# A change to a kernel

A Trainium2 kernel in Tile. Each change is traced through the code before it is run; then its result is given, and at the end why.

## The inputs

From the reference program:

~~~python
D_MODEL = 1024
BATCH = 1
SEQ = 1024
DEPTH = 2
N_MIXERS = 2
N_A_LAYERS = (DEPTH + 1) // 2
N_B_LAYERS = DEPTH // 2
CHUNK = 128
GATE_WIDTH = D_MODEL
GATE_GROUPS = 8
GATE_GROUP_DIM = GATE_WIDTH // GATE_GROUPS
WINDOW_DILATIONS = ((128, 1), (512, 4), (2048, 16))
N_DIL_GROUPS = len(WINDOW_DILATIONS)
ATT_HEADS = 8
HEAD_DIM = 64
ATT_WIDTH = ATT_HEADS * HEAD_DIM
N_BUCKETS = 32
MAX_EXACT = N_BUCKETS // 2
REL_MAX_DISTANCE = max(w for w, _ in WINDOW_DILATIONS)
D_FF = 4 * D_MODEL
EPS = 1e-6
NEG_INF = -1e30
kernel_name = "interleaved_gmlp_dilated_attention_trunk"
_drawn_inputs = setup_inputs
def setup_inputs(seed: int = 0) -> dict:
    key = jax.random.key(seed)
    ks = jax.random.split(key, 16)
    f32 = jnp.float32
    nrm = lambda k, shape, s: jax.random.normal(k, shape, f32) * s
    qkv_cols = 3 * N_DIL_GROUPS * ATT_HEADS * HEAD_DIM
    return {
        "x": jax.random.normal(ks[0], (BATCH, SEQ, D_MODEL), f32),
        "mix_norm_g": 1.0 + nrm(ks[1], (DEPTH, D_MODEL), 0.05),
        "mlp_norm_g": 1.0 + nrm(ks[2], (DEPTH, D_MODEL), 0.05),
        "final_norm_g": 1.0 + nrm(ks[3], (D_MODEL,), 0.05),
        "a_w_in": nrm(ks[4], (N_A_LAYERS, D_MODEL, 2 * GATE_WIDTH), D_MODEL ** -0.5),
        "a_ln_g": 1.0 + nrm(ks[5], (N_A_LAYERS, GATE_WIDTH), 0.05),
        "a_ln_b": nrm(ks[6], (N_A_LAYERS, GATE_WIDTH), 0.02),
        "a_w_s": nrm(ks[7], (N_A_LAYERS, GATE_GROUPS, CHUNK, CHUNK), CHUNK ** -0.5),
        "a_b_s": 1.0 + nrm(ks[8], (N_A_LAYERS, GATE_GROUPS, CHUNK), 0.1),
        "a_w_out": nrm(ks[9], (N_A_LAYERS, GATE_WIDTH, D_MODEL), GATE_WIDTH ** -0.5),
        "b_w_qkv": nrm(ks[10], (N_B_LAYERS, D_MODEL, qkv_cols), D_MODEL ** -0.5),
        "b_w_out": nrm(ks[11], (N_B_LAYERS, ATT_WIDTH, D_MODEL), ATT_WIDTH ** -0.5),
        "rel_bias": nrm(ks[12], (N_BUCKETS, N_DIL_GROUPS * ATT_HEADS), 0.5),
        "w_up": nrm(ks[13], (DEPTH, D_MODEL, D_FF), D_MODEL ** -0.5),
        "w_down": nrm(ks[14], (DEPTH, D_FF, D_MODEL), D_FF ** -0.5),
    }
def setup_inputs(seed=0):
    import zlib
    import numpy as np
    out = dict(_drawn_inputs(seed))
    spreads = {}
    factors = {'a_ln_g': 2.7, 'a_ln_b': 6.621}
    for name, (base, spread) in spreads.items():
        noise = np.random.default_rng([zlib.crc32(name.encode()), seed]).standard_normal(out[name].shape)
        drawn = base * np.exp(spread * noise) if base else spread * noise
        out[name] = __import__('jax').numpy.asarray(drawn.astype(out[name].dtype))
    for name, factor in factors.items():
        out[name] = (out[name] * factor).astype(out[name].dtype)
    return out
~~~

## The kernel

This version passes the check below. Parts that the changes do not touch are left out, as marked.

~~~python
from contextlib import ExitStack
import numpy as np
import concourse.bass as bass
import concourse.tile as tile
from concourse import mybir
from concourse._compat import with_exitstack
from concourse.masks import make_identity
F32 = mybir.dt.float32
F32R = mybir.dt.float32r
AF = mybir.ActivationFunctionType
ALU = mybir.AluOpType
PSUM = bass.MemoryType.PSUM
DRAM = bass.MemoryType.DRAM
P = 128
D = 1024
S = 1024
HALF = 512
KT = D // P
EPS = 1e-6
NEG = 1e30
BIG = 3.0e38
DIL = (1, 4, 16)
VEC = 384
def half(s):
    return slice(s * HALF, (s + 1) * HALF)
def blk(b, n=1):
    return slice(b * P, (b + n) * P)
class Event:
    def __init__(self):
        self.t = None
class Flow:
    def __init__(self):
        self.t, self.side = 0.0, []
    def add(self, gen, after=0.0):
        self.side.append([gen, (None, self.t + after)])
    def pe(self, ns):
        self.t += ns
    def ready(self, s):
        ev, at = s[1]
        if ev is None:
            return at
        return None if ev.t is None else ev.t + at
    def step(self, s):
        try:
            w = next(s[0])
            s[1] = (w[0], w[1]) if isinstance(w, tuple) else (None, self.t + w)
        except StopIteration:
            self.side.remove(s)
    def pump(self):
        while True:
            for s in self.side:
                at = self.ready(s)
                if at is not None and at <= self.t:
                    self.step(s)
                    break
            else:
                return
    def run(self, ns):
        self.t += ns
        self.pump()
    def until(self, there):
        while not there():
            at = [a for a in (self.ready(s) for s in self.side) if a is not None]
            self.t = max(self.t, min(at))
            self.pump()
    def drain(self):
        while self.side:
            at = [a for a in (self.ready(s) for s in self.side) if a is not None]
            self.t = max(self.t, min(at))
            self.pump()
ORDER = (1, 2, 0)
COL = 0.422
TRANSPOSE = 115.0
PRIO = 60
MMB = 3
NT = 11
LAT = dict(sum=2600.0, rms=2600.0, tile=1600.0, gate=8500.0, soft=4700.0, turn=4200.0, fe=1300.0, v=2000.0, qk=4000.0, merge=2600.0, out=700.0, fex=3.0, ve=1600.0)
@with_exitstack
def trunk(ctx: ExitStack, tc: tile.TileContext, xT, w_u, w_v, w_o, w_s, b_s, w_qkv, w_bo, rel,
          w_up, w_dn, w_dl, vecs, onehot, outT):
    nc = tc.nc
    flow = Flow()
    const = ctx.enter_context(tc.tile_pool(name="const", bufs=1))
    slots = ctx.enter_context(tc.tile_pool(name="slots", bufs=38))
    wpool = ctx.enter_context(tc.tile_pool(name="wpool", bufs=8))
    tpool = ctx.enter_context(tc.tile_pool(name="tpool", bufs=8))
    small = ctx.enter_context(tc.tile_pool(name="small", bufs=4))
    psm = ctx.enter_context(tc.tile_pool(name="psm", bufs=MMB, space=PSUM))
    psa = ctx.enter_context(tc.tile_pool(name="psa", bufs=8 - MMB, space=PSUM))
    dram = ctx.enter_context(tc.tile_pool(name="dram", bufs=2, space=DRAM))
    ctx.enter_context(tc.manual_schedule(engines={mybir.EngineType.PE}))
    def temp():
        return tpool.tile([P, HALF], F32, tag="t", name="t", bufs=NT)
    def spare():
        return tpool.tile([P, HALF], F32, tag="b", name="b", bufs=2)
    def rtemp():
        return tpool.tile([P, HALF], F32R, tag="t", name="tr", bufs=NT)
    def slot(shape=(P, S), dtype=F32, name="s"):
        return slots.tile(list(shape), dtype, tag="s", name=name)
    class Pair:
        def __init__(self, t):
            self.hi, self.lo = t[:, 0, :], t[:, 1, :]
        def split(self, src):
            n = src.shape[1]
            split(self.hi[:, 0:n], self.lo[:, 0:n], src)
            return self
        def both(self):
            return self.hi, self.lo
    def pair(name="y"):
        return Pair(slot((P, 2, HALF), F32R, name))
    def wpair(name="wp"):
        return Pair(wpool.tile([P, 2, HALF], F32R, tag="w", name=name))
    def raw():
        return tpool.tile([P, HALF], F32, tag="r", name="r", bufs=4)
    def load(src, t=None):
        src, n = src if isinstance(src, list) else [src], 0
        t = raw() if t is None else t
        for x in src:
            nc.sync.dma_start(t[:, n:n + x.shape[1]], x)
            n += x.shape[1]
        return t[:, 0:n]
    def mm_bank():
        return psm.tile([P, HALF], F32, tag="mm", name="mm")
    def at_bank():
        return psa.tile([P, HALF], F32, tag="at", name="at")
    def matmul(out, lhsT, rhs, passes=1, **kw):
        nc.tensor.matmul(out, lhsT, rhs, **kw)
        n = 1
        for d in rhs.shape[1:]:
            n *= d
        flow.pe(max(n, 64) * COL * passes)
    def transpose(out, src):
        nc.tensor.transpose(out, src, ident)
        flow.pe(TRANSPOSE)
    vec = const.tile([P, 7, KT], F32, name="vec")
    nc.scalar.dma_start(vec, vecs)
    ident = const.tile([P, P], F32, name="ident")
    make_identity(nc, ident)
    ones = const.tile([P, P], F32, name="ones")
    nc.vector.memset(ones, 1.0)
    scalars = small.tile([P, 2], F32, name="scalars", bufs=1)
# ... lines 142 to 144 left out
    h = [slot(name=f"h{k}") for k in range(KT)]
    def split(hi, lo, src):
        nc.scalar.activation(hi, src, AF.Copy)
        nc.vector.tensor_tensor(lo, src, hi.bitcast(F32), op=ALU.subtract)
    def weight(src, place=None):
        place = place or (lambda name: wpool.tile([P, D], F32R, tag="w", name=name))
        lo, hi = place("wlo"), place("whi")
        for i in range(2):
            split(hi[:, half(i)], lo[:, half(i)], load(src[:, half(i)]))
        return hi, lo
    def mm(bank, w, cols, x, ks=None):
        hi, lo = w
        n = len(cols)
        for k in range(n) if ks is None else ks:
            c = cols[k]
            flow.until(lambda: len(x) > k)
            matmul(bank, hi[:, c], x[k][0], start=(k == 0), stop=False)
            matmul(bank, hi[:, c], x[k][1], start=False, stop=False)
            matmul(bank, lo[:, c], x[k][0], start=False, stop=(k == n - 1))
            flow.pump()
    KCOLS = [blk(k) for k in range(KT)]
    def rsqrt(src, scale, out=None):
        n = src.shape[1]
        sd = small.tile([P, n], F32, tag="sd", name="sd")
        nc.scalar.activation(sd, src, AF.Sqrt, bias=eps, scale=scale)
        v = small.tile([P, n], F32, tag="rv", name="rv")
        nc.vector.tensor_scalar(v, src, scale, EPS, op0=ALU.mult, op1=ALU.add)
        r = small.tile([P, n], F32, tag="rr", name="rr")
        nc.vector.reciprocal(r, sd)
        a = small.tile([P, n], F32, tag="ra", name="ra")
        nc.vector.tensor_tensor(a, r, v, op=ALU.mult)
        nc.vector.scalar_tensor_tensor(a, a, -0.5, r, op0=ALU.mult, op1=ALU.mult)
        q = small.tile([P, n], F32, tag="rq", name="rq") if out is None else out
        nc.vector.scalar_tensor_tensor(q, a, 1.5, r, op0=ALU.add, op1=ALU.mult)
        return q
    class Square:
        def __init__(self, cols, two=False):
            self.cols, self.acc, self.two = cols, None, two
            self.n = cols.stop - cols.start
        def add(self, k):
            sq = temp()[:, 0:self.n]
            nc.scalar.activation(sq, h[k][:, self.cols], AF.Square)
            if k == 0:
                self.acc = sq
                self.parts = [sq]
            elif self.two and k in (1, KT - 1):
                self.parts.append(sq)
            elif self.two and k % 2:
                nc.vector.tensor_tensor(self.parts[1], self.parts[1], sq, op=ALU.add)
            elif k < KT - 1:
                nc.gpsimd.tensor_tensor(self.acc, self.acc, sq, op=ALU.add)
            elif self.n < HALF:
                self.parts.append(sq)
            else:
                nc.vector.tensor_tensor(self.acc, self.acc, sq, op=ALU.add)
        def rms(self, out=None):
            ps = at_bank()
            nb = self.n // P
            for b in range(nb):
                for i, x in enumerate(self.parts):
                    matmul(ps[:, b:b + 1], x[:, blk(b)], ones[:, 0:1], passes=2, start=(i == 0),
                           stop=(i == len(self.parts) - 1))
            with tc.high_priority(offset=PRIO):
                return rsqrt(ps[:, 0:nb], 1.0 / D, out)
    class Direct(Square):
        def __init__(self, cols):
            super().__init__(cols)
            self.parts, self.ps = [], [at_bank() for _ in range(self.n // P)]
        def add(self, k):
            sq = temp()[:, 0:self.n]
            nc.scalar.activation(sq, h[k][:, self.cols], AF.Square)
            self.parts.append(sq)
            if k > 1:
                self.sum(k - 2)
        def sum(self, k):
            for b, ps in enumerate(self.ps):
                matmul(ps[:, 0:1], self.parts[k][:, blk(b)], ones[:, 0:1], passes=2, start=k == 0, stop=k == KT - 1)
        def rms(self, out=None):
            for k in range(KT - 2, KT):
                self.sum(k)
            with tc.high_priority(offset=PRIO):
                v = temp()[:, 0:len(self.ps)]
                for b, ps in enumerate(self.ps):
                    nc.vector.tensor_copy(v[:, b:b + 1], ps[:, 0:1])
                return rsqrt(v, 1.0 / D, out)
    def spread(r):
        pb = at_bank()
        for b in range(r.shape[1]):
            transpose(pb[:, blk(b)], r[:, b:b + 1].to_broadcast([P, P]))
        return pb
    def normed(sq, gi, out):
        r = sq.rms()
        yield LAT["rms"]
        pb = spread(r)
        for k in range(KT):
            t = temp()
            nc.vector.scalar_tensor_tensor(t, h[k][:, sq.cols], vec[:, gi, k:k + 1], pb, op0=ALU.mult, op1=ALU.mult)
            hi, lo = pair().both()
            split(hi, lo, t)
            yield LAT["tile"]
            out.append((hi, lo))
    def start_norm(sq, gi):
        out = []
        flow.add(normed(sq, gi, out), LAT["sum"])
        return out
    def add_h(o, cols, ps):
        x = h[o][:, cols]
        nc.vector.tensor_tensor(x, x, ps, op=ALU.add)
    LAG = 3
    def lagged(n, load, w, cols, out, ys):
        lag = len(w)
        for s in range(2):
            b = [at_bank() if s or m >= MMB else mm_bank() for m in range(lag)]
            for k in range(len(cols)):
                for m in range(lag):
                    mm(b[m], w[m], cols, ys[s], (k,))
                    if k == len(cols) - 1:
                        out(m, s, b[m])
        for m in range(lag, n):
            both(load(m), cols, ys, lambda s, b: out(m, s, b))
    def both(w, cols, ys, out):
        for s in range(2):
            b = mm_bank()
            mm(b, w, cols, ys[s])
            out(s, b)
    SEVEN = (5, 6, 1, 7, 3, 2, 4)
    def three(bank, w, c, x, start, stop, own=slice(0, HALF), **kw):
        matmul(bank, w.hi[:, c], x.hi[:, own], start=start, stop=False, **kw)
        matmul(bank, w.hi[:, c], x.lo[:, own], start=False, stop=False, **kw)
        matmul(bank, w.lo[:, c], x.hi[:, own], start=False, stop=stop, **kw)
    def product(bank, w, xs, more=False):
        for k, x in enumerate(xs):
            three(bank, w, blk(k), x, not more and k == 0, k == len(xs) - 1, skip_group_check=True)
            flow.pump()
    def mixed():
        got = []
        def one():
            if not got:
                two = slot((P, 2, HALF), F32, "r2")
                got.extend([raw(), two[:, 1, :], raw(), two[:, 0, :]])
            return got.pop()
        return one
    class Weights:
        def __init__(self, src, own=None, place=None, late=(2, 5, 6, 7, 3)):
            self.own, self.place, self.late = own or raw, place or wpair, late
            self.w = {}
            self.r = {ij: load(src(*ij), self.own()) for ij in ((1, 0), (1, 1), (0, 0), (0, 1))}
        def __getitem__(self, p):
            return self.w[p]
        def split(self, p, src):
            self.w[p] = self.place().split(src)
        def steps(self):
            r, tt = self.r, nc.gpsimd.tensor_tensor
            self.split(4, r[1, 1])
            r3 = temp()[:, 0:r[0, 0].shape[1]]
            tt(r3, r[0, 0], r[1, 0], op=ALU.subtract)
            tt(r[1, 0], r[1, 0], r[1, 1], op=ALU.add)
            tt(r[1, 1], r[1, 0], r[0, 0], op=ALU.subtract)
            yield
            self.split(1, r[0, 0])
            tt(r[0, 0], r[0, 1], r[1, 1], op=ALU.subtract)
            yield
            src = {2: r[0, 1], 5: r[1, 0], 6: r[1, 1], 7: r3, 3: r[0, 0]}
            for p in self.late:
                self.split(p, src[p])
                yield
    FIRST = (3, 6, 2, 7, 5)
    def ahead(w):
        it = w.steps() if w else iter(())
        return lambda: next(it, None)
    def plain(src):
        w = {}
        for j in range(2):
            for i in range(2):
                w[i, j] = wpair().split(load(src(i, j)))
        return w
    def up(layer, q):
        return lambda i, j: w_up[layer, q, i, j]
    def classical(x, first, s, banks):
        for n, (j, k) in enumerate((j, k) for j in range(2) for k in range(4)):
            xs = x.blocks[j, s]
            flow.until(lambda: len(xs) > k)
            for t, b in enumerate(banks):
                three(b, first[t // 2][t % 2, j], blk(k), xs[k], n == 0, n == 7)
                flow.pump()
    class Terms:
        def __init__(self):
            self.blocks = {(j, s): [] for j in range(2) for s in range(2)}
            self.t = {1: self.blocks[0, 0], 2: self.blocks[1, 0], 3: self.blocks[1, 1], 4: [], 5: [], 6: [], 7: []}
            self.kept, self.formed = [], False
        def first(self, sq, gi):
            r = sq.rms()
            yield LAT["rms"]
            pb = spread(r)
            for k in range(KT):
                if k < 4:
                    self.kept.append(slot((P, 2, HALF), F32, "keep"))
                y = self.kept[k % 4][:, k // 4, :]
                nc.vector.scalar_tensor_tensor(y, h[k][:, sq.cols], vec[:, gi, k:k + 1], pb, op0=ALU.mult, op1=ALU.mult)
                x = pair().split(y)
                yield LAT["tile"]
                self.blocks[k // 4, 0].append(x)
                if k >= 4:
                    nc.gpsimd.tensor_tensor(y, y, self.kept[k % 4][:, 0, :], op=ALU.subtract)
        def second(self, sq, gi, then=None):
            r = sq.rms()
            yield 2 * LAT["rms"]
            pb = spread(r)
            raws = [slot((P, 2, HALF), F32, "raws") for _ in range(4)]
            for j in range(2):
                for k in range(4):
                    o, y = 4 * j + k, raws[k][:, j, :]
                    nc.vector.scalar_tensor_tensor(y, h[o][:, sq.cols], vec[:, gi, o:o + 1], pb, op0=ALU.mult, op1=ALU.mult)
                    x = pair().split(y)
                    yield LAT["tile"]
                    self.blocks[j, 1].append(x)
            if then:
                then()
            tt, sums = nc.vector.tensor_tensor, []
            for k in range(5):
                if k < 4:
                    z, y0, t1, t2 = raws[k], self.kept[k][:, 0, :], temp(), temp()
                    tt(t1, z[:, 0, :], y0, op=ALU.subtract)
                    tt(t2, z[:, 1, :], t1, op=ALU.subtract)
                    sums.append((t1, t2))
                if k:
                    for p, t in zip((5, 6), sums[k - 1]):
                        self.t[p].append(pair(f"t{p}").split(t))
                yield LAT["tile"]
            for z, y in zip(raws, self.kept):
                nc.gpsimd.tensor_tensor(y[:, 0, :], z[:, 1, :], z[:, 0, :], op=ALU.subtract)
                nc.gpsimd.tensor_tensor(y[:, 1, :], y[:, 1, :], y[:, 0, :], op=ALU.subtract)
            self.formed = True
        def rest(self):
            flow.until(lambda: self.formed)
            for k, x in enumerate(self.kept):
                t3, t4 = x[:, 0, :], x[:, 1, :]
                if k == 3:
                    t4 = temp()
                    nc.gpsimd.tensor_copy(t4, x[:, 1, :])
                self.t[7].append(pair("t3").split(t3))
                self.t[4].append(pair("t4").split(t4))
    def start_terms(sq, s, gi, terms, *then):
        flow.add((terms.second if s else terms.first)(sq, gi, *then), (1 + s) * LAT["sum"])
    vg = {}
    wsh = slot((P, 8, P), F32R, "wsh")
    wsl = slot((P, 8, P), F32R, "wsl")
    rb = slot((P, 8, P), F32, "rb")
    rsb = slot(name="rsb")
    rs = const.tile([P, 8], F32, name="rs")
    ys = [[], []]
    sq = [Square(half(0)), Square(half(1))]
    def load_x(s, k):
        nc.sync.dma_start(h[k][:, half(s)], xT[k * P:(k + 1) * P, half(s)])
    def scaled(s, k):
        x, g = h[k][:, half(s)], vec[:, 0, k:k + 1]
        hi, lo = pair().both()
        if (s, k) == (0, 0):
            nc.vector.tensor_scalar(hi, x, g, None, op0=ALU.mult)
        else:
            nc.scalar.activation(hi, x, AF.Copy, scale=g)
        nc.vector.scalar_tensor_tensor(lo, x, g, hi.bitcast(F32), op0=ALU.mult, op1=ALU.subtract)
        ys[s].append((hi, lo))
        sq[s].add(k)
    def spread_rms(s):
        pb = spread(rs[:, 4 * s:4 * s + 4])
        nc.scalar.activation(rsb[:, half(s)], pb, AF.Copy)
        yield 0
    def gate_weights():
        for i in range(2):
            wsr = temp()
            w3 = wsr.rearrange("p (g t) -> p g t", g=4)
            nc.scalar.dma_start(w3, w_s[:, 4 * i:4 * i + 4, :])
            nc.gpsimd.affine_select(w3, w3, pattern=[[0, 4], [1, P]], compare_op=ALU.is_ge, fill=0.0,
                                    base=0, channel_multiplier=-1)
            split(wsh[:, 4 * i:4 * i + 4, :], wsl[:, 4 * i:4 * i + 4, :], w3)
            bs = temp()
            nc.scalar.dma_start(bs, b_s[:, i * HALF:(i + 1) * HALF].partition_broadcast(P))
            yield 6000
            ps = at_bank()
            matmul(ps, ones, wsr, passes=4, start=True, stop=True)
            for g in range(4):
                m = 4 * i + g
                nc.vector.scalar_tensor_tensor(rb[:, m, :], ps[:, blk(g)], vec[:, 6, m:m + 1],
                                               bs[:, blk(g)], op0=ALU.mult, op1=ALU.add)
    v_done = [Event() for _ in range(8)]
    gated = [Event() for _ in range(8)]
    def spatial():
        for n in range(8):
            yield v_done[n], 600
            v = vg[n]
            st = small.tile([P, 2, 6], F32, tag="bn", name="bn")
            for i in range(2):
                nc.vector.bn_stats(st[:, i, :], v[:, i * HALF:(i + 1) * HALF])
            mv = small.tile([P, 2], F32, tag="mv", name="mv")
            nc.vector.bn_aggr(mv, st.rearrange("p a b -> p (a b)"))
            r = rsqrt(mv[:, 1:2], 1.0)
            parts = []
            for i in range(2):
                t, hi, lo = temp(), rtemp(), rtemp()
                c = slice(i * HALF, (i + 1) * HALF)
                nc.vector.tensor_scalar(t, v[:, c], mv[:, 0:1], r, op0=ALU.subtract, op1=ALU.mult)
                split(hi, lo, t)
                parts.append((hi, lo))
            yield LAT["gate"]
            for i in range(2):
                hi, lo = parts[i]
                ps = at_bank()
                for g in range(4):
                    o, m = ps[:, blk(g)], 4 * i + g
                    matmul(o, hi[:, blk(g)], wsh[:, m, :], start=True, stop=False)
                    matmul(o, hi[:, blk(g)], wsl[:, m, :], start=False, stop=False)
                    matmul(o, lo[:, blk(g)], wsh[:, m, :], start=False, stop=True)
                for g in range(4):
                    m = 4 * i + g
                    nc.vector.scalar_tensor_tensor(v[:, blk(m)], ps[:, blk(g)], vec[:, 5, m:m + 1], rb[:, m, :],
                                                   op0=ALU.mult, op1=ALU.add)
                yield 500
            gated[n].t = flow.t
    def v_out(banks, chunks):
        for n in chunks:
            for f in range(2):
                if (n, f) in banks:
                    if n not in vg:
                        vg[n] = slot(name="vg")
                    nc.scalar.activation(vg[n][:, half(f)], banks.pop((n, f)), AF.Gelu, scale=rs[:, n:n + 1])
            v_done[n].t = v_done[n].t or flow.t
    for gi, chunks in enumerate(((0, 1, 2), (3, 4, 5), (6, 7))):
        banks = {}
        for k in range(KT):
            if gi == 0:
                load_x(0, k)
            if gi == 0:
                scaled(0, k)
            w = weight(w_v[k])
            if gi == 0 and k > 5:
                load_x(1, k - 6)
            if gi == 0 and k == 7:
                flow.add(gate_weights())
            if gi == 1:
                if k < 6:
                    load_x(1, k + 2)
                if k == 0:
                    flow.add(spatial())
                    scaled(1, 0)
                if k < 7:
                    scaled(1, k + 1)
            if k == 0:
                for i, n in enumerate(chunks):
                    for f in range(2):
                        banks[n, f] = mm_bank() if 2 * i + f >= 6 - MMB else at_bank()
            order = [(e, i, n, f) for i, n in enumerate(chunks) for f in range(2) for e in range(3)]
            if gi == 0 and k == 0:
                order.sort(key=lambda t: (t[0], t[3]))
            for e, i, n, f in order:
                x, c = ys[n // 4][k], blk(n % 4)
                matmul(banks[n, f], x[e == 1][:, c], w[e == 2][:, half(f)], start=(k == 0 and e == 0),
                       stop=(k == 7 and e == 2))
                if e == 2:
                    flow.pump()
                if k == 7 and e == 2 and f == 1:
                    if i == 0 and gi < 2:
                        sq[gi].rms(rs[:, 4 * gi:4 * gi + 4])
                        flow.add(spread_rms(gi), 4000)
                    else:
                        v_out(banks, chunks[:i + 1])
    def u_out(m, s, ps):
        t = temp()
        nc.vector.tensor_tensor(t, ps, rsb[:, half(s)], op=ALU.mult)
        nc.scalar.activation(t, t, AF.Gelu)
        for b in range(4):
            x = vg[4 * s + b][:, blk(m)]
            nc.vector.tensor_tensor(x, x, t[:, blk(b)], op=ALU.mult)
    def u_split(s):
        out = []
        for m in range(8):
            hi, lo = pair().both()
            for b in range(4):
                split(hi[:, blk(b)], lo[:, blk(b)], vg[4 * s + b][:, blk(m)])
            out.append((hi, lo))
        return out
    us = []
    for tiles in ((0, 1, 2), (3,), (4,), (5, 6, 7)):
        w = [weight(w_u[m]) for m in tiles]
        for s in range(2):
            for i, m in enumerate(tiles):
                b = mm_bank()
                mm(b, w[i], KCOLS, ys[s])
                flow.until(lambda: gated[4 * s + 3].t is not None)
                u_out(m, s, b)
            if tiles[-1] == 7:
                us.append(u_split(s))
    sq = [Square(half(0)), Square(half(1))]
    terms = Terms()
    for tiles in ((0, 1), (2,), (3,), (4, 5, 6, 7)):
        w = [weight(w_o[m]) for m in tiles]
        for s in range(2):
            for i, m in enumerate(tiles):
                b = mm_bank()
                mm(b, w[i], KCOLS, us[s])
                add_h(m, half(s), b)
                sq[s].add(m)
            if tiles[-1] == 7:
                start_terms(sq[s], s, 1, terms)
                if s == 0:
                    first = [plain(up(0, q)) for q in range(2)]
    hidden = {}
    def hidden_tile(k, what):
        if (k, what) not in hidden:
            hidden[k, what] = dram.tile([P, HALF], F32, tag=f"hid{k}_{what}", name=f"hid{k}_{what}", bufs=1)
        return hidden[k, what]
    def kept(k, terms):
        for what, t in terms.items():
            nc.sync.dma_start(hidden_tile(k, what), t)
    def squared(t, src=None):
        nc.scalar.activation(t, t if src is None else src, AF.Relu)
        nc.scalar.activation(t, t, AF.Square)
    def hidden_terms(q, c11, c21, c12, c22, t2, store=True):
        t3 = spare()
        nc.vector.tensor_tensor(t3, c22, c12, op=ALU.subtract)
        nc.vector.tensor_tensor(c12, c12, c11, op=ALU.subtract)
        if store:
            kept(q, {1: c11, 3: c22, 7: t3, 5: c12})
        nc.vector.tensor_tensor(t2, c22, c12, op=ALU.subtract)
        t4 = spare()
        nc.vector.tensor_tensor(t4, c21, t2, op=ALU.subtract)
        if store:
            kept(q, {2: c21, 6: t2, 4: t4})
        return {1: c11, 3: c22, 7: t3, 5: c12, 2: c21, 6: t2, 4: t4}
    def classical_terms(q):
        c11, c12, c22, c21 = (load(hidden_tile(q, what), temp()) for what in (1, (0, 1), 3, 2))
        t3, t4 = spare(), spare()
        tt = nc.vector.tensor_tensor
        tt(t3, c22, c12, op=ALU.subtract)
        tt(c12, c12, c11, op=ALU.subtract)
        tt(c11, c22, c12, op=ALU.subtract)
        tt(t4, c21, c11, op=ALU.subtract)
        kept(q, {7: t3, 5: c12, 6: c11, 4: t4})
    def mlp(layer, x, first, last):
        def up_weights(q):
            return Weights(up(layer, q), own=mixed() if q > 3 else None, **(dict(late=FIRST) if q == 2 else {}))
        tiles = [(q, i) for q in range(2) for i in range(2)]
        c = {}
        for s in range(2):
            banks = [at_bank() if (n < 2) == (s == 1) else mm_bank() for n in range(4)]
            if s == 0:
                banks = [mm_bank() if n < 3 else at_bank() for n in range(4)]
            classical(x, first, s, banks)
            for b, (q, i) in zip(banks, tiles):
                c[q, i, s] = temp()
                with tc.high_priority(offset=PRIO):
                    squared(c[q, i, s], b)
                what = {(0, 0): 1, (1, 0): 2, (0, 1): (0, 1), (1, 1): 3}[i, s]
                kept(q, {what: c[q, i, s]})
            if s == 0:
                w = up_weights(2)
                for _ in w.steps():
                    pass
        x.rest()
        for q in range(2, 16):
            down = Down(layer) if q == 15 else None
            wn = down.weights(0) if down else up_weights(q + 1)
            more = ahead(wn)
            more()
            def first_sum(src):
                t = temp()
                with tc.high_priority(offset=PRIO):
                    nc.scalar.activation(t, src, AF.Copy)
                return t
            def plus(x, y, out=None):
                out = temp() if out is None else out
                with tc.high_priority(offset=PRIO):
                    nc.vector.tensor_tensor(out, x, y, op=ALU.add)
                return out
            if q == 2:
                a = mm_bank()
                product(a, w[1], x.t[1])
                more()
                u = first_sum(a)
                d = at_bank()
                product(d, w[3], x.t[3])
                more()
                b = at_bank()
                product(b, w[6], x.t[6])
                more()
                plus(u, b, u)
                product(a, w[2], x.t[2], True)
                more()
                c11 = temp()
                squared(c11, a)
                e = at_bank()
                product(e, w[7], x.t[7])
                more()
                c22 = plus(u, e)
                f = at_bank()
                product(f, w[5], x.t[5])
                more()
                plus(c22, f, c22)
                c12 = plus(u, f)
                plus(c12, d, c12)
                squared(c12)
                squared(c22)
            else:
                b = at_bank()
                product(b, w[6], x.t[6])
                more()
                u = first_sum(b)
                if down:
                    down.take(14, held, SEVEN[:4])
                a = mm_bank()
                product(a, w[1], x.t[1])
                more()
                plus(u, a, u)
                if down:
                    down.take(14, held, SEVEN[4:])
                d = at_bank()
                product(d, w[5], x.t[5])
                more()
                c22 = plus(u, d)
                if down:
                    down.early(SEVEN[:4])
                e = at_bank()
                product(e, w[7], x.t[7])
                more()
                plus(c22, e, c22)
                squared(c22)
                if down:
                    down.early(SEVEN[4:])
                product(a, w[2], x.t[2], True)
                more()
                c11 = temp()
                squared(c11, a)
                product(d, w[3], x.t[3], True)
                more()
                c12 = plus(u, d)
                squared(c12)
            product(e, w[4], x.t[4], True)
            more()
            c21 = plus(u, e)
            squared(c21)
            if q in (5, 8):
                classical_terms((q - 5) // 3)
            if q < 14:
                hidden_terms(q, c11, c21, c12, c22, u)
            elif q == 14:
# ... lines 690 to 695 left out
    class Down:
        def __init__(self, layer):
            self.layer = layer
            self.order = [14, *range(14)]
            self.x = {k: {} for k in self.order}
            self.u = {}
            self.todo = [(t % 4, range(max(0, t - 3), min(t, 14) + 1)) for t in range(18)]
        def weights(self, t, **kw):
            a, ks = self.todo[t]
            runs = []
            for k in (self.order[i] for i in ks):
                if runs and k == runs[-1][1]:
                    runs[-1][1] += 1
                else:
                    runs.append([k, k + 1])
            return Weights(lambda i, j: [w_dn[self.layer, a, i, j][:, lo * P:hi * P] for lo, hi in runs], **kw)
        def take(self, k, src, which):
            for p in which:
                self.x[k][p] = pair("hx").split(src[p])
        def early(self, which):
            src = {}
            for n, p in enumerate(which):
                if n % 2 == 0:
                    two = slot((P, 2, HALF), F32, "hr")
                src[p] = load(hidden_tile(0, p), two[:, n % 2, :])
            self.take(0, src, which)
        def inputs(self, t, which):
            k = self.order[t] if t < 15 else 0
            if k:
                self.take(k, {p: load(hidden_tile(k, p), temp()) for p in which}, which)
        def run(self, w):
            for t, (a, ks) in enumerate(self.todo):
                hs = {(i, s): h[a + 4 * i][:, half(s)] for i in range(2) for s in range(2)}
                wn = None
# ... lines 730 to 733 left out
                def xs(p):
                    return [self.x[self.order[k]][p] for k in ks]
                def add(i, s, src, engine=nc.vector):
                    with tc.high_priority(offset=PRIO if engine is nc.vector else 0):
                        engine.tensor_tensor(hs[i, s], hs[i, s], src, op=ALU.add)
# ... lines 739 to 789 left out
        def ends(self, s):
            if s == 0:
                self.xe = {}
                self.we = [pair("we").split(load(w_dl[self.layer, a], temp())) for a in range(4)]
            for j in range(2):
                self.xe[j, s] = pair("xe").split(load(hidden_tile(15, (j, s)), temp()))
        def close(self, last):
            for cols, after in last:
                s, n = cols.start // HALF, cols.stop - cols.start
                own = slice(cols.start - s * HALF, cols.stop - s * HALF)
                sq = (Direct if n < HALF and cols.stop == S else Square)(cols)
                for o in range(8):
                    b = mm_bank()
# ... lines 803 to 809 left out
    tab = small.tile([33, 24], F32, name="tab", bufs=1)
    nc.vector.memset(tab[32:33, :], NEG)
    nc.scalar.dma_start(tab[0:32, :], rel)
    bvec = dram.tile([8, 3, VEC], F32, name="bvec", bufs=1)
    def bias_rows():
        for g in range(3):
            oh = temp()
            nc.scalar.dma_start(oh[0:33, 0:VEC], onehot[:, g, :])
            yield 12000
            ps = at_bank()
            matmul(ps[0:8, 0:VEC], tab[:, 8 * g:8 * g + 8], oh[0:33, 0:VEC], passes=4, start=True, stop=True)
            bv = temp()
            nc.vector.tensor_copy(bv[0:8, 0:VEC], ps[0:8, 0:VEC])
            nc.sync.dma_start(bvec[:, g, :], bv[0:8, 0:VEC])
    flow.add(bias_rows())
    units = [(hp, g) for hp in range(4) for g in ORDER]
    NU = len(units)
    def qkv(*tiles):
        at = [3 * (units[i][0] * 3 + units[i][1]) + m for i, m in tiles]
        return lambda i, j: w_qkv[at[i]][:, half(j)]
    xa = Terms()
    firsts = []
    hd = [dram.tile([P, S], F32, tag=f"hd{k}", name=f"hd{k}", bufs=1) for k in range(KT)]
    def spill():
        for k in range(KT):
            nc.sync.dma_start(hd[k], h[k])
    def begin_attention(sq):
        if not firsts:
            firsts.extend(plain(qkv(*t)) for t in (((0, 0), (0, 1)), ((0, 2), (1, 0))))
            start_terms(sq, 0, 2, xa)
        else:
            start_terms(sq, 1, 2, xa, spill)
# ... lines 842 to 860 left out
    def permuted(t, s, g):
        d = DIL[g]
        if g == 0:
            return t[:, half(s)]
        n = HALF // d
        return t.rearrange("p (r q) -> p q r", r=d)[:, s * n:(s + 1) * n, :]
    def own(t, g):
        return t if g == 0 else t.rearrange("p (q r) -> p q r", r=DIL[g])
    class Unit:
        pass
    U = []
    for hp, g in units:
        u = Unit()
        u.hp, u.g = hp, g
        u.qk, u.scored, u.v, u.pv = Event(), Event(), Event(), Event()
        u.V, u.left, u.vt, u.tiles, u.out = None, 2, {}, {}, 0
        U.append(u)
    merged = {(hp, i): Event() for hp in range(4) for i in range(2)}
    valued = {(hp, i): Event() for hp in range(4) for i in range(2)}
    def place(g, kb):
        return (kb % 2, kb // 2) if g == 1 else (kb // 4, kb % 4)
# ... lines 882 to 899 left out
    def put(dst, a, b):
        if b is None:
            nc.scalar.activation(dst, a, AF.Copy)
        else:
            nc.vector.tensor_tensor(dst, a, b, op=ALU.add)
    def out_v(i, s, a, b):
        u = U[i]
        ready = []
        with tc.high_priority(offset=PRIO):
            if u.g < 2:
                t = temp()
                put(t if u.g == 0 else t.rearrange("p (r q) -> p q r", r=4), own(a, u.g),
                    None if b is None else own(b, u.g))
                ready.append((s, t))
            else:
                for e in range(2):
# ... lines 916 to 945 left out
    def out(tile, s, a, b=None, over=False):
        i, m = tile
        if m == 2:
            out_v(i, s, a, b)
        else:
            out_qk(i, m, s, a, b, over)
    def seven(w, x, more, put_out, begun=None, first=False):
        def one(p, bank=None):
            new = bank is None
            bank = mm_bank() if new else bank
            product(bank, w[p], x.t[p], p in (2, 3, 4) and not (first and p == 3))
            more()
            return bank
        def copied(src):
            t = temp()
            with tc.high_priority(offset=PRIO):
                nc.scalar.activation(t, src, AF.Copy)
            return t
        def plus(x, y, out=None):
            out = temp() if out is None else out
            with tc.high_priority(offset=PRIO):
                nc.vector.tensor_tensor(out, x, y, op=ALU.add)
            return out
# ... lines 969 to 997 left out
    def geometry(g, j):
        if g == 2:
            keys = [(2 * j, 1), (2 * j + 1, 1)]
        elif g == 1:
            keys = [(2 * j, 1), (2 * j, 2)]
        else:
            keys = [(2 * j - 1, 2) if j else (0, 1), (2 * j, 2)]
        at = [0, keys[0][1] * P]
        return keys, at, at[1] + keys[1][1] * P
    def scores(u, j):
# ... lines 1008 to 1018 left out
        for hd in range(2):
            p = temp()
            for i in range(2):
# ... lines 1022 to 1027 left out
                nc.scalar.activation(p[:, c], p[:, c], AF.Exp, bias=m, scale=-1.0, accum_out=dn)
            ps.append(p)
        return ps
    def turned(u, j, ps, last=False):
        _, _, width = geometry(u.g, j)
        out = []
        for p in ps:
            pt = at_bank()
            for b in range(width // P):
                transpose(pt[:, blk(b)], p[:, blk(b)])
            ph, pl = pair("p").both() if last else (rtemp(), rtemp())
            with tc.high_priority(offset=PRIO):
                split(ph[:, :width], pl[:, :width], pt[:, :width])
            out.append((ph, pl))
        return out
    def values(u, j, pts):
        keys, at, _ = geometry(u.g, j)
        parts = {}
        for i in range(2):
            for x in range(keys[i][1]):
                parts.setdefault(keys[i][0] + x, []).append((at[i] + x * P, i * P))
        pv = at_bank()
        for hd in range(2):
            lst = list(parts.items())
            for n, (kb, cs) in enumerate(lst):
                pc, oc, w = cs[0][0], hd * 2 * P + cs[0][1], len(cs) * P
                tv, at_ = place(u.g, kb)
# ... lines 1055 to 1058 left out
        for hd in range(2):
# ... lines 1060 to 1062 left out
            nc.vector.tensor_tensor(o, o, pv[r, c], op=ALU.add)
    half_done = Event()
    def attention():
        seq = [(i, j) for i in range(NU) for j in range(4)]
        done = {}
        def begin(n):
            i, j = seq[n]
            u = U[i]
            if j == 0:
                u.st = small.tile([P, 8, 2, 2], F32, tag=f"st{u.g}", name=f"st{u.g}", bufs=2)
# ... lines 1073 to 1081 left out
        ts = begin(0)
        for n, (i, j) in enumerate(seq[:-4]):
            u = U[i]
            yield max(0.0, ts + LAT["soft"] - flow.t)
# ... lines 1086 to 1106 left out
        def pair(x):
            yield u.v, 0
            if x == 0:
                u.N = slot(name="N")
            for j in (2 * x, 2 * x + 1):
                values(u, j, pts[j])
            valued[u.hp, x].t = flow.t
# ... lines 1114 to 1124 left out
    def exchange(u):
        g = u.g
        sc = dram.tile([S, 4], F32, tag=f"sc{g}", name=f"sc{g}")
# ... lines 1128 to 1134 left out
        e = small.tile([P, 8, 2, 2], F32, tag=f"ex{g}", name=f"ex{g}", bufs=1)
# ... lines 1136 to 1138 left out
    def merge(hp, i):
# ... lines 1140 to 1144 left out
        mn = small.tile([P, 4, 2], F32, tag="mn", name="mn", bufs=2)
        nc.vector.tensor_tensor(mn, e[0][:, :, :, 0], e[1][:, :, :, 0], op=ALU.min)
        nc.vector.tensor_tensor(mn, mn, e[2][:, :, :, 0], op=ALU.min)
        f = small.tile([P, 3, 4, 2], F32, tag="f", name="f", bufs=2)
# ... lines 1149 to 1151 left out
        dn = small.tile([P, 4, 2], F32, tag="dn", name="dn", bufs=2)
        d2 = small.tile([P, 4, 2], F32, tag="d2", name="d2", bufs=2)
# ... lines 1154 to 1162 left out
        def factors(g):
            fe = temp()
            with tc.high_priority(offset=PRIO):
                nc.scalar.activation(fe.rearrange("p (b a c) -> p b a c", b=4, a=2),
                                     f[:, g, :, :, None].to_broadcast([P, 4, 2, 64]), AF.Copy)
            return fe
        def spread_factors(fe):
            pb = at_bank()
            for b in range(4):
                transpose(pb[:, blk(b)], fe[:, blk(b)])
            return pb
# ... lines 1174 to 1188 left out
        N = us_[0].N[:, half(i)]
# ... lines 1190 to 1194 left out
        if hp < 3:
            if i == 0:
                kept_N[hp] = dram.tile([P, S], F32, tag=f"N{hp}", name=f"N{hp}", bufs=1)
# ... lines 1198 to 1203 left out
    def split_N(hp, i, N):
        hi, lo = pair("o").both()
        split(hi, lo, N)
        outs[hp, i] = (hi, lo)
    wbo = {}
    def proj_load(hp):
        if hp not in wbo:
            wbo[hp] = weight(w_bo[hp], lambda name: slot(dtype=F32R, name=name))
    def proj_mm(hp, i, m, b, start, stop):
        proj_load(hp)
        w, x = wbo[hp], outs[hp, i]
        matmul(b, w[0][:, blk(m)], x[0], start=start, stop=False)
        matmul(b, w[0][:, blk(m)], x[1], start=False, stop=False)
        matmul(b, w[1][:, blk(m)], x[0], start=False, stop=stop)
    def project_three(i, m):
        b = mm_bank()
        for hp in range(3):
            proj_mm(hp, i, m, b, hp == 0, hp == 2)
        with tc.high_priority(offset=PRIO):
            add_h(m, half(i), b)
        flow.pump()
    def project_last(i, rest):
        for m in range(8):
            b = mm_bank()
            for hp in range(3) if m in rest else ():
                proj_mm(hp, i, m, b, hp == 0, False)
            proj_mm(3, i, m, b, m not in rest, True)
            add_h(m, half(i), b)
            sq[i].add(m)
            flow.pump()
    def ahead_of_last():
        N = [slot(name="N") for _ in range(3)]
# ... lines 1236 to 1266 left out
    xa.rest()
    for n, two in enumerate(quads):
        wn = Weights(qkv(*quads[n + 1])) if n + 1 < len(quads) else None
        more = ahead(wn)
# ... lines 1271 to 1285 left out
    for i in range(2):
        flow.until(lambda: (3, i) in outs)
        project_last(i, rest if i else ())
        start_terms(sq[i], i, 3, terms)
    first.append(plain(up(1, 1)))
    quarter = lambda i: slice(i * 256, (i + 1) * 256)
    def final(sq):
        n, far = HALF // sq.n, {}
        for k in {0: (1, 3, 5), 512: (0, 4), 768: (0,)}[sq.cols.start]:
            far[k] = temp().rearrange("p (k t) -> p k t", k=n)
# ... lines 1296 to 1314 left out
    def finish(sq):
        flow.add(final(sq), LAT["sum"])
    mlp(1, terms, first, [(half(0), finish), (quarter(2), finish), (quarter(3), finish)])
    flow.drain()
def _bucket(d):
    n_buckets, exact, far = 32, 16, 2048
    nf = np.maximum(d, 1).astype(np.float32)
    large = exact + (np.log(nf / np.float32(exact)) / np.float32(np.log(far / exact))
                     * np.float32(n_buckets - exact)).astype(np.int32)
    return np.where(d < exact, d, np.minimum(large, n_buckets - 1))
def _onehot():
    e = np.zeros((33, 3, VEC), np.float32)
    rel = np.arange(VEC) - (P - 1)
    for g, d in enumerate(DIL):
        ok = (rel >= 0) & (rel <= P)
        row = np.where(ok, _bucket(np.clip(rel, 0, P) * d), 32)
        e[row, g, np.arange(VEC)] = np.where(ok, -1.0, 1.0)
    return e
def _stationary(w):
    k, m = w.shape
    return np.ascontiguousarray(w.reshape(k // P, P, m // P, P).transpose(2, 1, 0, 3).reshape(m // P, P, k))
def kernel(**inputs):
# ... lines 1337 to 1341 left out
    qkv = a["b_w_qkv"][0].reshape(D, 3, 3, 4, P).transpose(0, 3, 2, 1, 4).reshape(D, 36 * P)
    up = a["w_up"].reshape(2, 2, 4, P, 2, 16, P).transpose(0, 5, 4, 1, 3, 2, 6).reshape(2, 16, 2, 2, P, HALF)
    dn = a["w_down"].reshape(2, 2, 16, P, 2, 4, P).transpose(0, 5, 4, 1, 3, 2, 6)
    arrays = {
# ... lines 1346 to 1349 left out
        "w_s": a["a_w_s"][0].transpose(2, 0, 1),
        "b_s": a["a_b_s"][0].reshape(1, D),
        "w_qkv": _stationary(qkv),
        "w_bo": a["b_w_out"][0].reshape(4, P, D),
        "rel": a["rel_bias"],
        "w_up": up,
        "w_dn": dn[..., 0:15, :].reshape(2, 4, 2, 2, P, 15 * P),
        "w_dl": dn[..., 15, :].transpose(0, 1, 4, 2, 3, 5).reshape(2, 4, P, HALF),
        "vecs": np.stack([col(a["mix_norm_g"][0]), col(a["mlp_norm_g"][0]), col(a["mix_norm_g"][1]),
                          col(a["mlp_norm_g"][1]), col(a["final_norm_g"]), col(a["a_ln_g"][0]),
# ... lines 1360 to 1364 left out
    for name, v in arrays.items():
        v = np.ascontiguousarray(v)
        maps[f"in_{name}"] = v
        args.append(nc.dram_tensor(f"in_{name}", v.shape, mybir.dt.from_np(v.dtype), kind="ExternalInput").ap())
    args.append(nc.dram_tensor("outT", (D, S), F32, kind="ExternalOutput").ap())
# ... lines 1370 to 1374 left out
~~~

## The check

Each version is built for the chip and then run in the instruction-level simulator with its race detector on. The run must end, and the outputs must be finite and agree with the reference within bounds. A version can fail by a data race, a semaphore race, a deadlock, NaN or inf, wrong values, a read of memory that it has not written, or a refusal by the build. The simulator fills memory that was never written with NaN and refuses most reads of bytes that still belong to an earlier tile. Tile gives a tile its slot at its first write; tiles of one tag take their slots in the order in which the code first writes them, while other ready work may be reordered; a deadlock over slots is found when the kernel is built.

## Change 1, to the kernel above

~~~diff
--- before.py
+++ after.py
@@ -420,7 +420,7 @@
             split(wsh[:, 4 * i:4 * i + 4, :], wsl[:, 4 * i:4 * i + 4, :], w3)
             bs = temp()
             nc.scalar.dma_start(bs, b_s[:, i * HALF:(i + 1) * HALF].partition_broadcast(P))
-            yield 6000
+            yield 8000
             ps = at_bank()
             matmul(ps, ones, wsr, passes=4, start=True, stop=True)
             for g in range(4):
@@ -480,13 +480,13 @@
             if gi == 0 and k > 5:
                 load_x(1, k - 6)
             if gi == 0 and k == 7:
+                scaled(1, 0)
                 flow.add(gate_weights())
             if gi == 1:
                 if k < 6:
                     load_x(1, k + 2)
                 if k == 0:
                     flow.add(spatial())
-                    scaled(1, 0)
                 if k < 7:
                     scaled(1, k + 1)
             if k == 0:
~~~

### Trace

1. Hunk 1: in `gate_weights`, the delay after the loads changes from 6000 to 8000 on both trips of `i`. It moves the `ps` matmul and the writes `rb[:, m, :]` later in emitted order. It touches `rb` (tag "s"), `wsr` and `bs` (tag "t") and one "at" bank per trip. Hunk 2: `scaled(1, 0)` moves from gi=1, k=0 to gi=0, k=7, ahead of `flow.add(gate_weights())`. It touches `h[0]` half 1, one `pair()` (tag "s") and one "t" temp, which becomes `sq[1].acc`.

2. Hunk 2: is `h[0][:, half(1)]` written before the moved read? `if gi == 0 and k > 5: load_x(1, k - 6)` issues `load_x(1, 0)` at k=6 and `load_x(1, 1)` at k=7, both before the moved line. Tile adds the DMA wait, so the data is there.

3. Hunk 2: does `ys[1]` keep its order? k=7 appends index 0. At gi=1, `scaled(1, k + 1)` for k=0..6 appends 1..7, and chunk 3 (block 0 of `ys[0]`? no: `n // 4` = 0 for n=3) does not need `ys[1]`; chunks 4 and 5 at k use `ys[1][k]`, already present. Closed.

4. Hunk 2: slots? Tag "s" holds h 8, wsh/wsl/rb/rsb 4, ys pairs 16, vg 8, which is 36 of 38. No early wait arises from the changed order. Of 11 "t" slots, the earlier `acc` adds one long-lived tile beside `sq[0].acc` and the first `wsr`, `bs`. Around the first spatial step there are `acc`, `wsr`, `bs`, a transient square and six spatial temps at most, `sq[0].acc` being released by its matmuls. That is ten, so no circular wait is seen.

5. Hunk 1: delays here are emission positions, not hardware waits. Does the later emission still put every `rb` write before `spatial` reads it? `flow.t` is followed from zero at the gi=0, k=7 matmuls. One 512-column matmul is 512 × 0.422 = 216 ns, and `flow.pump()` follows every three, or 648 ns.

6. At 0.648 us `gate_weights` takes its first step: it splits `wsh[:, 0:4]`, loads `bs` and yields 8000, ready at 8.648. After chunk 0, `sq[0].rms` adds 4 × 64 × 0.422 × 2 = 216 ns, giving 1.513, and `spread_rms` is due at 5.513. Chunk 1 ends at 2.809, where `v_out` sets `v_done[0]`. Chunk 2 ends at 4.105.

7. At gi=1, k=0 `flow.add(spatial())` is issued at 4.105. At the pump at 4.754 its `yield v_done[n], 600` is already due (3.409), so it emits statistics and splits for chunk 0 and yields `LAT["gate"]` = 8500: ready at 13.254.

8. At 6.05 `spread_rms` runs, four transposes at 115 ns, giving 6.510. Later pumps are at 7.158, 7.806, 8.455 and 9.103. At 9.103 the second gate step runs: a four-pass matmul of 864 ns brings 9.967 and `rb` rows m=0..3 are written. Trip i=1 then splits `wsh[:, 4:8]` and yields 8000: ready at 17.967.

9. Pumps continue to 13.857, where `spatial` resumes. Its i=0 half reads `rb` rows 0..3, written at step 8. Twelve 128-column matmuls take 648 ns to 14.505, and `yield 500` makes it ready at 15.005. The next pump, at 15.153, runs i=1: `nc.vector.scalar_tensor_tensor(v[:, blk(m)], ps[:, blk(g)], vec[:, 5, m:m + 1], rb[:, m, :], ...)` with m=4..7.

10. Who has written `rb[:, 4:8, :]` by 15.153? Only the third step of `gate_weights`, due at 17.967. No event ties `spatial` to it; `v_done` covers `vg` alone.

11. Check against the old 6000: second gate step at 7.158, ending 8.022, then ready at 14.022. Spatial's i=0 at 13.856 brings 14.504, the same pump loop then runs the gate step since 14.022 has passed, and i=1 follows later. The arithmetic thus agrees with the passing version, whose order held by about one pump.

12. Can Tile repair the order? Dependencies follow traced order, so the later write to rows 4..7 becomes a write after this read. The read takes bytes of `rb` that nobody has written, in a first-use slot that the simulator fills with NaN.

13. Hunk 2 closes: its load precedes it and its slots fit. Hunk 1 fails deterministically: for chunk 0, the second half of the gate reads `rb` rows 4..7 before their write is emitted. The forecast is a read of never-written memory, with NaN in `vg[0]` as the same fault's other face.

Verdict before the run: it reads memory that it has not written, or goes out of bounds (chance of passing: 4 in 100).

### Result

The version read memory that it had not written, or went out of bounds.

~~~text
RuntimeError: Attempt to read data for sbuf tensor rb_102 (id: 20) accessed memory that's uninitialized
~~~

## Trying a fix

Steps 9 and 10 found it: `rb_102` is the tile `rb`, whose rows 4 to 7 `spatial` reads for chunk 0 ahead of the write postponed by `yield 8000`. The repair must supply the missing order between `gate_weights` and `spatial`, without the old delay.

~~~diff
--- before.py
+++ after.py
@@ -428,4 +428,6 @@
                 nc.vector.scalar_tensor_tensor(rb[:, m, :], ps[:, blk(g)], vec[:, 6, m:m + 1],
                                                bs[:, blk(g)], op0=ALU.mult, op1=ALU.add)
+            rb_done[i].t = flow.t
+    rb_done = [Event() for _ in range(2)]
     v_done = [Event() for _ in range(8)]
     gated = [Event() for _ in range(8)]
@@ -449,4 +451,5 @@
             yield LAT["gate"]
             for i in range(2):
+                yield rb_done[i], 0
                 hi, lo = parts[i]
                 ps = at_bank()
~~~

Each half of `spatial` is now emitted only after its `rb`, `wsh` and `wsl` rows. The wait comes before `at_bank()`, so no bank is held across it. Meanwhile up to four split temps, `wsr`, `bs`, `acc` and a square fit in 11 "t" slots, and `flow.until` still orders the later gate reads. The remaining risk is a slot deadlock from the shifted emission, which looks small. Chance of passing: 88 in 100.

The patched version passed the check.

The run confirms that `rb_done[i]` puts each read of `rb` after its write, with the 8000 delay and the moved `scaled(1, 0)` both kept; the patched version was not run on a chip. It cures the fault. Chunk 0's second half gives up its earlier emission. `rsb` also depends on the emission clock, with a wider margin: `u_out` awaits no event set by `spread_rms`, but its wait for `gated` comes after the 600 and 8500 of `spatial`, which outlast the delay of 4000.

## Why change 1 failed

The deciding rule is that Tile takes dependencies from the traced order: a reader emitted before its writer gets no dependency on it. Before the change only the delays protected these lines, since the last rows were emitted in the same pump as, and ahead of, the read. A chip would be harmed too, since the emitted order makes chunk 0 use whatever bytes SBUF holds (not run).

The trace in hindsight. The forecast was right. Steps 8 to 10 decided it, and their clock holds on a recount, as does step 11's check with 6000: 7.158 + 0.864 + 6 = 14.022. The result settles which object was unwritten, as `rb` is named; by the recount the rows are 4 to 7. Step 13's "NaN in `vg[0]`" was not reached, since the simulator stopped at the read. Step 13's clearing of the moved `scaled(1, 0)` is supported by the patched version, which keeps it. No deciding step rested on left-out lines.

To carry over. When a change alters a delay that only places emitted code, replay the emission clock and check that each reader of a tile is still emitted after the write whose value it needs, unless an event ties the two.
